# A change to a kernel

A Trainium2 kernel in Tile for eight cores. Each change is traced through the code before it is run; then its result is given, and at the end why.

## The inputs

From the reference program:

~~~python
D_MODEL = 2048
BATCH = 1
SEQ = 256
DEPTH = 2
CONV_DIM = D_MODEL // 2
CONV_GROUPS = 8
CONV_GROUP_DIM = CONV_DIM // CONV_GROUPS
CONV_WIDTH = 31
CONV_PAD = (CONV_WIDTH - 1) // 2
SGU_DIM = D_MODEL // 2
SGU_HEADS = 8
SGU_HEAD_DIM = SGU_DIM // SGU_HEADS
CHUNK = 128
IN_DIM = 2 * CONV_DIM + 2 * SGU_DIM
MIX_DIM = CONV_DIM + SGU_DIM
FNET_GROUPS = 8
FNET_GROUP_DIM = D_MODEL // FNET_GROUPS
D_FF = ((8 * D_MODEL + 3 * 256 - 1) // (3 * 256)) * 256
N_EVEN = (DEPTH + 1) // 2
N_ODD = DEPTH // 2
RMS_EPS = 1e-6
LN_EPS = 1e-5
kernel_name = "hybrid_conv_sgu_fnet_encoder"
_first_inputs = setup_float32
_narrow_inputs = setup_float32
~~~

The reference program's inputs, by name, type and shape, before any split over the cores:

~~~text
x: bfloat16 [1, 256, 2048]
mix_norm_g: bfloat16 [2, 2048]
ffn_norm_g: bfloat16 [2, 2048]
final_norm_g: bfloat16 [2048]
ab_w_in: bfloat16 [1, 2048, 4096]
conv_dw_w: bfloat16 [1, 31, 1024]
conv_dw_b: bfloat16 [1, 1024]
conv_ln_g: bfloat16 [1, 1024]
conv_ln_b: bfloat16 [1, 1024]
sgu_ln_g: bfloat16 [1, 1024]
sgu_ln_b: bfloat16 [1, 1024]
sgu_w: bfloat16 [1, 8, 128, 128]
sgu_b: bfloat16 [1, 8, 128]
ab_w_out: bfloat16 [1, 2048, 2048]
fnet_w_out: bfloat16 [1, 2048, 2048]
fnet_b_out: bfloat16 [1, 2048]
ffn_w_gate: bfloat16 [2, 2048, 5632]
ffn_w_up: bfloat16 [2, 2048, 5632]
ffn_w_down: bfloat16 [2, 5632, 2048]
~~~

## The kernel

This version passes the check below. Lines that stand in the diff are not repeated here, as marked.

~~~python
import ml_dtypes
import numpy as np
import concourse.bass as bass
from concourse import mybir
AF = mybir.ActivationFunctionType
OP = mybir.AluOpType
AX = mybir.AxisListType
BF = mybir.dt.bfloat16
F32 = mybir.dt.float32
PSUM = bass.MemoryType.PSUM
G8 = [list(range(8))]
RMS_EPS = 1e-6
LN_EPS = 1e-5
D = 2048
FS = 704
def input_shard_spec():
    m = ("core_a", "core_b", "hbm")
    return {
        "conv_dw_w": (None, None, m),
        "conv_dw_b": (None, m),
        "conv_ln_g": (None, m),
        "conv_ln_b": (None, m),
        "sgu_ln_g": (None, m),
        "sgu_ln_b": (None, m),
        "sgu_w": (None, m, None, None),
        "sgu_b": (None, m, None),
        "ab_w_out": (None, None, m),
        "fnet_w_out": (None, None, m),
        "fnet_b_out": (None, m),
        "ffn_w_gate": (None, None, m),
        "ffn_w_up": (None, None, m),
        "ffn_w_down": (None, m, None),
    }
def _tables():
    ident = np.eye(128)
    center = 0.5 * (np.eye(128) - 1.0 / 128)
    n = np.arange(256)
    ang = 2 * np.pi * np.outer(n, n) / 256
    c, s = np.cos(ang) / 16, np.sin(ang) / 16
    dft = np.concatenate([c, s, -s], axis=1).reshape(2, 128, 768).transpose(1, 0, 2)
    return (
        np.concatenate([ident, center], axis=1).astype(ml_dtypes.bfloat16),
        np.ascontiguousarray(dft).astype(ml_dtypes.bfloat16),
    )
def kernel(tc, ins, outs):
    nc = tc.nc
    ins = {k: v[tuple(slice(None) for _ in v.shape)] for k, v in ins.items()}
    PE, ACT, DVE, POOL, SP = nc.tensor, nc.scalar, nc.vector, nc.gpsimd, nc.sync
    out = outs[0][0]
    x = ins["x"][0]
    t_id, t_dft = _tables()
    d_id = nc.inline_tensor(t_id, "tab_id")
    d_dft = nc.inline_tensor(t_dft, "tab_dft")
    pid = SP.partition_id()
    import contextlib
    with contextlib.ExitStack() as es:
        def pool(name, **kw):
            return es.enter_context(tc.tile_pool(name=name, bufs=1, **kw))
        cst = pool("cst")
        wts = pool("wts")
        act = pool("act")
        rcv = pool("rcv")
        tmp = es.enter_context(tc.tile_pool(name="tmp", bufs=2))
        pm = es.enter_context(tc.tile_pool(name="pm", bufs=6, space=PSUM))
        pq = es.enter_context(tc.tile_pool(name="pq", bufs=2, space=PSUM))
        def mmps(name="mm"):
# ... lines 67 to 142 stand in the diff
            ("x1a", [128, 8, 256], BF), ("x1b", [128, 8, 256], BF), ("f0a", [128, 8, 1], F32), ("f0b", [128, 8, 1], F32),
            ("p0a", [128, 8, 256], BF), ("p0b", [128, 8, 256], BF), ("m1", [128, 8, 2], F32),
            ("f1a", [128, 8, 1], F32), ("f1b", [128, 8, 1], F32),
            ("oa", [128, 8, 258], BF), ("ob", [128, 8, 258], BF),
        ):
            R[name] = rcv.tile(shape, dt, name="r_" + name)
        extra = {"fya": "yc", "fyb": "ys", "x3a": "x1a", "x3b": "x1b", "p1a": "p0a", "p1b": "p0b"}
        cc = es.enter_context(tc.collective(
            replica_groups=G8, shared_outs=[t[:] for t in R.values()], sems=len(R) + len(extra)))
        sem = dict(zip([*R, *extra], cc.sems))
        for k, v in extra.items():
            R[k] = R[v]
        def xchg(name, src, kind="repeat"):
            pat = "R p f -> S p R f" if kind == "repeat" else "R p S f -> S p R f"
            inc = cc.remote_dma_broadcast_einops(R[name][:], src, remote_sem=sem[name], **{kind: pat})
            cc.wait_inc(sem[name], inc, acquire=[R[name][:]])
# ... lines 159 to 234 stand in the diff
                PE.matmul(ps[:, 0:256], lhsT=wi[g][:, k, :], rhs=xT[:, k, :], start=(k == 0), stop=(k == 15))
# ... lines 236 to 244 stand in the diff
                PE.matmul(pv[:, h * 128:(h + 1) * 128], lhsT=xT[:, k, h * 128:(h + 1) * 128], rhs=wi[3][:, k, :],
                          start=(k == 0), stop=(k == 15))
# ... lines 247 to 284 stand in the diff
        sm = act.tile([128, 2], F32, name="sm2")
        DVE.tensor_tensor(out=sm[:], in0=ss[:, 0:2], in1=ss[:, 0:2], op=OP.mult)
        sv = act.tile([128, 2], F32, name="sv")
# ... lines 288 to 320 stand in the diff
            DVE.tensor_scalar(s[:], s[:], 1.0 / D, RMS_EPS, OP.mult, OP.add)
            rsqrt(o, s[:])
        def r_bcast(name):
            r = tmp.tile([128, 1], F32, name="rr")
            stat_r(r[:], name, 1)
            dg = tmp.tile([128, 128], F32, name="dgf")
            DVE.tensor_scalar(dg[:], ident, r[:], None, OP.mult)
            ps = smps()
            PE.matmul(ps[:, 0:128], lhsT=ones[:], rhs=dg[:], start=True, stop=True)
# ... lines 330 to 383 stand in the diff
                        ms = [q * 2 + j, 8 + q * 2 + j]
                        for b, m in zip(banks, ms):
                            for k in range(5):
                                PE.matmul(b[:, j * 128:(j + 1) * 128], lhsT=wdm[k][:, m * 128:(m + 1) * 128],
                                          rhs=hT[:, h, k, :], start=(k == 0), stop=False)
                        for i, b in enumerate(banks):
# ... lines 390 to 435 stand in the diff
                n = 0
                for t in range(2):
                    for part in range(2):
                        PE.matmul(ps[:, m * 128:(m + 1) * 128],
                                  lhsT=uv[:, t, part * 256 + m * 128:part * 256 + (m + 1) * 128],
                                  rhs=dft[:, t, part * 512 + h * 128:part * 512 + (h + 1) * 128],
# ... lines 442 to 481 stand in the diff
            s = tmp.tile([128, 1], F32, name="fs")
            DVE.tensor_reduce(s[:], ro[:, :, 256:258], axis=AX.XY, op=OP.add)
            DVE.tensor_scalar(s[:], s[:], 1.0 / D, RMS_EPS, OP.mult, OP.add)
            rf = tmp.tile([128, 1], F32, name="rf")
            rsqrt(rf[:], s[:])
            ot = tmp.tile([128, 8, 256], BF, name="ot", tag="big")
            DVE.tensor_scalar(ot[:, 0:5, :], ro[:, 0:5, 0:256], rf[:], None, OP.mult)
            ACT.activation(ot[:, 5:8, :], ro[:, 5:8, 0:256], AF.Copy, scale=rf[:])
            SP.dma_start(out=out[h * 128:(h + 1) * 128, :], in_=ot[:].rearrange("p r f -> p (r f)"))
~~~

## The check

Each version is built for the chip and then run in the instruction-level simulator with its race detector on. The run must end, and the outputs must be finite and agree with the reference within bounds. A version can fail by a data race, a semaphore race, a deadlock, NaN or inf, wrong values, a read of memory that it has not written, or a refusal by the build. The simulator fills memory that was never written with NaN and refuses most reads of bytes that still belong to an earlier tile. Tile gives a tile its slot at its first write; tiles of one tag take their slots in the order in which the code first writes them, while other ready work may be reordered; a deadlock over slots is found when the kernel is built.

## Change 1, to the kernel above

~~~diff
--- before.py
+++ after.py
@@ -67,76 +67,82 @@
             return pm.tile([128, 512], F32, name=name, tag="mm")
         def smps(name="sm"):
             return pq.tile([128, 512], F32, name=name, tag="sm")
+        es.enter_context(tc.manual_schedule())
+        dep_info = mybir.DependencyInfo(mybir.DependencyClass.Sync, mybir.DependencyReason.DATA)
+        gate = [None]
+        def load(o, i):
+            d = SP.dma_start(out=o, in_=i)
+            if gate[0] is not None:
+                tc.add_manual_dep(d.ins, gate[0].ins.name, dep_info, reason="exchange first")
+            return d
         xh = [act.tile([128, D], BF, name=f"xh{h}", tag=f"pm{h}") for h in range(2)]
         idt = cst.tile([128, 256], BF, name="idt")
-        rows = cst.tile([64, 128], BF, name="rows")
+        rowa = cst.tile([47, 128], BF, name="rowa")
+        rowb = cst.tile([13, 128], BF, name="rowb")
+        row1 = cst.tile([1, 768], BF, name="row1")
+        sw = cst.tile([128, 128], BF, name="sw")
+        ACT.dma_start(out=rowa[0:16], in_=ins["mix_norm_g"][0].rearrange("(n p) -> n p", p=128))
+        ACT.dma_start(out=rowa[16:47], in_=ins["conv_dw_w"][0])
+        SP.dma_start(out=idt[:], in_=d_id[:])
         for h in range(2):
             SP.dma_start(out=xh[h][:], in_=x[h * 128:(h + 1) * 128, :])
-        ACT.dma_start(out=idt[:], in_=d_id[:])
         ident, center = idt[:, 0:128], idt[:, 128:256]
-        pa = ACT.partition_id()
-        r16 = lambda ap: ap.rearrange("(n p) -> n p", p=128)
-        ACT.dma_start(out=rows[0:16], in_=r16(ins["mix_norm_g"][0]))
-        ACT.dma_start(out=rows[31:62], in_=ins["conv_dw_w"][0])
         wi = [wts.tile([128, 16, 128], BF, name=f"wi{g}", tag=f"wi{g}") for g in range(4)]
         wsrc = ins["ab_w_in"][0].rearrange("(n p) f -> p n f", p=128)
-        for g in (1, 0, 3, 2):
+        def load_wi(g):
             for hh in range(2):
-                SP.dma_start(
-                    out=wi[g][:, hh * 8:hh * 8 + 8, :],
-                    in_=wsrc[:, hh * 8:hh * 8 + 8, bass.ds(pid * 128 + 1024 * g, 128)])
-        ACT.dma_start(out=rows[16:18], in_=ins["mix_norm_g"][1:2, bass.ds(pa * 256, 256)].rearrange("a (n p) -> (a n) p", p=128))
-        ACT.dma_start(out=rows[18:20], in_=ins["ffn_norm_g"][0:1, bass.ds(pa * 256, 256)].rearrange("a (n p) -> (a n) p", p=128))
-        ACT.dma_start(out=rows[20:22], in_=ins["ffn_norm_g"][1:2, bass.ds(pa * 256, 256)].rearrange("a (n p) -> (a n) p", p=128))
-        ACT.dma_start(out=rows[22:24], in_=ins["fnet_b_out"][0].rearrange("(n p) -> n p", p=128))
-        ACT.dma_start(out=rows[24:26], in_=ins["final_norm_g"][0:256].rearrange("(n p) -> n p", p=128))
-        ACT.dma_start(out=rows[26:27], in_=ins["conv_dw_b"])
-        ACT.dma_start(out=rows[27:28], in_=ins["conv_ln_g"])
-        ACT.dma_start(out=rows[28:29], in_=ins["conv_ln_b"])
-        ACT.dma_start(out=rows[29:30], in_=ins["sgu_ln_g"])
-        ACT.dma_start(out=rows[30:31], in_=ins["sgu_ln_b"])
-        sw = cst.tile([128, 128], BF, name="sw")
-        ACT.dma_start(out=sw[:], in_=ins["sgu_w"][0, 0])
-        row1 = cst.tile([1, 512], BF, name="row1")
-        ACT.dma_start(out=row1[:, 0:128], in_=ins["sgu_b"][0])
-        ACT.dma_start(out=row1[:, 128:256], in_=ins["sgu_ln_b"])
+                load(wi[g][:, hh * 8:hh * 8 + 8, :],
+                     wsrc[:, hh * 8:hh * 8 + 8, bass.ds(pid * 128 + 1024 * g, 128)])
+        own = lambda ap: ap[:, bass.ds(pid * 256, 256)].rearrange("a (n p) -> (a n) p", p=128)
+        load_wi(1)
+        load(sw[:], ins["sgu_w"][0, 0])
+        load(row1[:, 0:128], ins["sgu_b"][0])
+        load(row1[:, 128:256], ins["sgu_ln_b"])
+        load_wi(0)
+        load(rowb[6:7], ins["conv_dw_b"])
+        load(rowb[7:8], ins["conv_ln_g"])
+        load(rowb[8:9], ins["conv_ln_b"])
+        load(rowb[9:10], ins["sgu_ln_g"])
+        load_wi(3)
+        load(rowb[0:2], own(ins["mix_norm_g"][1:2]))
+        load(rowb[2:4], own(ins["ffn_norm_g"][0:1]))
+        load(rowb[4:6], own(ins["ffn_norm_g"][1:2]))
+        load_wi(2)
         fg = ins["final_norm_g"].rearrange("(a d) -> a d", a=1)
-        ACT.dma_start(out=row1[:, 256:512], in_=fg[:, bass.ds(pa * 256, 256)])
+        load(row1[:, 256:512], fg[:, bass.ds(pid * 256, 256)])
+        load(row1[:, 512:768], ins["fnet_b_out"])
+        load(rowb[10:13], ins["conv_dw_w"][0, 0:3])
         xo = act.tile([128, 2, 256], BF, name="xo")
-        ACT.dma_start(out=xo[:], in_=x.rearrange("(h p) f -> p h f", p=128)[:, :, bass.ds(pa * 256, 256)])
+        load(xo[:], x.rearrange("(h p) f -> p h f", p=128)[:, :, bass.ds(pid * 256, 256)])
+        def load_sq(w, key):
+            for hh in range(2):
+                load(w[:, hh * 8:hh * 8 + 8, :],
+                     ins[key][0].rearrange("(n p) f -> p n f", p=128)[:, hh * 8:hh * 8 + 8, :])
         wo = wts.tile([128, 16, 256], BF, name="wo")
-        for hh in range(2):
-            SP.dma_start(out=wo[:, hh * 8:hh * 8 + 8, :],
-                         in_=ins["ab_w_out"][0].rearrange("(n p) f -> p n f", p=128)[:, hh * 8:hh * 8 + 8, :])
-        def load_gu(l):
-            w = wts.tile([128, 16, 2 * FS], BF, name=f"gu{l}", tag="gu")
-            srcs = [ins[k][l].rearrange("(n p) f -> p n f", p=128) for k in ("ffn_w_gate", "ffn_w_up")]
-            for j, s in enumerate(srcs):
-                for lo, hi in ((0, 256), (256, 640)):
-                    for hh in range(2):
-                        SP.dma_start(out=w[:, hh * 8:hh * 8 + 8, j * 640 + lo:j * 640 + hi], in_=s[:, hh * 8:hh * 8 + 8, lo:hi])
-            for j, s in enumerate(srcs):
-                SP.dma_start(out=w[:, :, 1280 + 64 * j:1344 + 64 * j], in_=s[:, :, 640:704])
-            return w
-        def load_d(l):
-            w = [wts.tile([128, D], BF, name=f"wd{l}_{k}", tag=f"wi{k}" if l == 1 and k < 4 else f"wd{l}_{k}") for k in range(5)]
-            wt = wts.tile([128, D // 2], BF, name=f"wdt{l}")
+        load_sq(wo, "ab_w_out")
+        gus, wds = {}, {}
+        for l in range(2):
+            gus[l] = (wts.tile([128, 16, 2, 256], BF, name=f"gua{l}", tag="gua"),
+                      wts.tile([128, 16, 2, 448], BF, name=f"gub{l}", tag="gub"))
+            wds[l] = ([wts.tile([128, D], BF, name=f"wd{l}_{k}", tag=f"wi{k}" if l == 1 and k < 4 else f"wd{l}_{k}") for k in range(5)],
+                      wts.tile([128, D // 2], BF, name=f"wdt{l}"))
+        def load_gu(l, lo, hi, js=(0, 1), hhs=(0, 1)):
+            for j in js:
+                s = ins[("ffn_w_gate", "ffn_w_up")[j]][l].rearrange("(n p) f -> p n f", p=128)
+                for hh in hhs:
+                    k = slice(hh * 8, hh * 8 + 8)
+                    o = gus[l][0][:, k, j, lo:hi] if hi <= 256 else gus[l][1][:, k, j, lo - 256:hi - 256]
+                    load(o, s[:, k, lo:hi])
+        def load_d(l, ks, tail=True):
             s = ins["ffn_w_down"][l]
-            for k in range(5):
-                SP.dma_start(out=w[k][:], in_=s[k * 128:(k + 1) * 128, :])
-            SP.dma_start(out=wt[0:64, :], in_=s[640:704, 0:1024])
-            SP.dma_start(out=wt[64:128, :], in_=s[640:704, 1024:2048])
-            return w, wt
-        gu0 = load_gu(0)
-        wd0 = load_d(0)
+            for k in ks:
+                load(wds[l][0][k][:], s[k * 128:(k + 1) * 128, :])
+            if tail:
+                load(wds[l][1][0:64, :], s[640:704, 0:1024])
+                load(wds[l][1][64:128, :], s[640:704, 1024:2048])
+        load_gu(0, 0, 256, js=(0,))
         dft = cst.tile([128, 2, 768], BF, name="dft")
-        SP.dma_start(out=dft[:], in_=d_dft[:])
         wf = wts.tile([128, 16, 256], BF, name="wf")
-        for hh in range(2):
-            SP.dma_start(out=wf[:, hh * 8:hh * 8 + 8, :],
-                         in_=ins["fnet_w_out"][0].rearrange("(n p) f -> p n f", p=128)[:, hh * 8:hh * 8 + 8, :])
-        wd1 = load_d(1)
-        gu1 = load_gu(1)
         R = {}
         for name, shape, dt in (
             ("yc", [128, 8, 256], BF), ("ys", [128, 8, 256], BF), ("sst", [128, 8, 4], F32),
@@ -159,76 +165,60 @@
         ones = cst.tile([128, 128], F32, name="ones")
         onesb = cst.tile([128, 128], BF, name="onesb")
         nhalf = cst.tile([128, 4], F32, name="nhalf")
-        POOL.memset(ones[:], 1.0)
-        POOL.memset(onesb[:], 1.0)
-        POOL.memset(nhalf[:], -0.5)
         ypad = act.tile([128, 286], BF, name="ypad")
-        POOL.memset(ypad[:], 0.0)
+        DVE.memset(ones[:], 1.0)
+        DVE.memset(onesb[:], 1.0)
+        DVE.memset(nhalf[:], -0.5)
+        DVE.memset(ypad[:], 0.0)
         dum = cst.tile([1, 8], F32, name="dum")
-        ACT.activation(dum[:], nhalf[0:1, 0:4].broadcast_to([1, 8]) if False else ones[0:1, 0:8], AF.Gelu)
+        ACT.activation(dum[:], ones[0:1, 0:8], AF.Gelu)
+        def rsqrt(o, v):
+            POOL.tensor_tensor(out=o, in0=v, in1=nhalf[:, 0:v.shape[-1]], op=OP.pow)
         psc = smps()
-        PE.matmul(psc[:, 0:62], lhsT=rows[0:62, :], rhs=ident[0:62, 0:62], start=True, stop=True)
-        col = cst.tile([128, 62], F32, name="col")
-        DVE.tensor_copy(col[:], psc[:, 0:62])
-        def rsqrt(o, v):
-            n = v.shape[-1]
-            POOL.tensor_tensor(out=o, in0=v, in1=nhalf[:, 0:n], op=OP.pow)
+        PE.matmul(psc[:, 0:47], lhsT=rowa[:], rhs=ident[0:47, 0:47], start=True, stop=True)
+        cola = cst.tile([128, 47], F32, name="cola")
+        colt = cst.tile([128, 31], BF, name="colt")
+        DVE.tensor_copy(cola[:], psc[:, 0:47])
+        DVE.tensor_copy(colt[:], psc[:, 16:47])
+        cm = act.tile([128, 31, 128], BF, name="cm")
+        def build_cm(lo, hi):
+            n = hi - lo
+            DVE.tensor_tensor(out=cm[:, lo:hi, :], in0=center.unsqueeze(1).broadcast_to([128, n, 128]),
+                              in1=colt[:, lo:hi].unsqueeze(2).broadcast_to([128, n, 128]), op=OP.mult)
+        build_cm(0, 8)
         xT = act.tile([128, 16, 256], BF, name="xT")
         st0 = act.tile([128, 2], F32, name="st0")
         rs0 = act.tile([128, 2], F32, name="rs0")
         v0 = act.tile([128, 2], F32, name="v0")
+        psT = {}
         for h in range(2):
             jk = tmp.tile([128, D], BF, name="jk", tag="big")
-            if h == 0:
-                ACT.activation(jk[:], xh[h][:], AF.Square, accum_out=st0[:, h:h + 1])
-            else:
-                DVE.scalar_tensor_tensor(jk[:], xh[h][:], 1.0, xh[h][:], OP.mult, OP.mult, accum_out=st0[:, h:h + 1])
-            DVE.tensor_scalar(v0[:, h:h + 1], st0[:, h:h + 1], 1.0 / D, RMS_EPS, OP.mult, OP.add)
-            rsqrt(rs0[:, h:h + 1], v0[:, h:h + 1])
-            dg = tmp.tile([128, 128], BF, name="dg")
-            DVE.tensor_scalar(dg[:], ident, rs0[:, h:h + 1], None, OP.mult)
+            ACT.activation(jk[:], xh[h][:], AF.Square, accum_out=st0[:, h:h + 1])
+        for h in range(2):
             for b in range(4):
-                ps = mmps()
+                ps = psT[h, b] = mmps()
                 for j in range(4):
                     PE.matmul(ps[:, j * 128:(j + 1) * 128], lhsT=xh[h][:, (b * 4 + j) * 128:(b * 4 + j + 1) * 128],
-                              rhs=dg[:], start=True, stop=True)
-                if b % 2 == 0:
+                              rhs=ident, start=True, stop=True)
+                if (h, b) in ((1, 2), (1, 3)):
+                    for j in range(4):
+                        ACT.activation(xT[:, b * 4 + j, h * 128:(h + 1) * 128], ps[:, j * 128:(j + 1) * 128],
+                                       AF.Copy, scale=cola[:, b * 4 + j:b * 4 + j + 1])
+                else:
                     DVE.tensor_tensor(
                         out=xT[:, b * 4:b * 4 + 4, h * 128:(h + 1) * 128],
                         in0=ps[:].rearrange("p (a b) -> p a b", a=4),
-                        in1=col[:, b * 4:b * 4 + 4].unsqueeze(2).broadcast_to([128, 4, 128]), op=OP.mult)
-                else:
-                    for j in range(4):
-                        ACT.activation(xT[:, b * 4 + j, h * 128:(h + 1) * 128], ps[:, j * 128:(j + 1) * 128],
-                                       AF.Copy, scale=col[:, b * 4 + j:b * 4 + j + 1])
-        cm = act.tile([128, 31, 128], BF, name="cm")
-        for k in range(31):
-            (POOL if k % 3 else DVE).tensor_scalar(cm[:, k, :], center, col[:, 31 + k:32 + k], None, OP.mult)
-        psb = smps()
-        bcol = cst.tile([128, 1], BF, name="bcol")
-        DVE.tensor_scalar(bcol[:], col[:, 26:27], 2.0, None, OP.mult)
-        PE.matmul(psb[0:1, 0:128], lhsT=bcol[:], rhs=center, start=True, stop=True)
-        brow = cst.tile([1, 128], BF, name="brow")
-        DVE.tensor_copy(brow[:], psb[0:1, 0:128])
-        pst = smps()
-        PE.matmul(pst[:, 0:128], lhsT=sw[:], rhs=ident, start=True, stop=True)
-        swT = cst.tile([128, 128], BF, name="swT")
-        DVE.tensor_copy(swT[:], pst[:, 0:128])
-        pss = smps()
-        PE.matmul(pss[0:1, 0:128], lhsT=onesb[:, 0:1], rhs=swT[:], start=True, stop=True)
-        srow = cst.tile([1, 128], F32, name="srow")
-        DVE.tensor_copy(srow[:], pss[0:1, 0:128])
-        lbrow = cst.tile([1, 128], F32, name="lbrow")
-        DVE.tensor_copy(lbrow[:], row1[:, 128:256])
-        psB = smps()
-        PE.matmul(psB[:, 0:128], lhsT=onesb[0:1, :], rhs=row1[:, 0:128], start=True, stop=False)
-        PE.matmul(psB[:, 0:128], lhsT=lbrow[:], rhs=srow[:], start=False, stop=True)
-        sbias = cst.tile([128, 128], F32, name="sbias")
-        DVE.tensor_copy(sbias[:], psB[:, 0:128])
-        psg = smps()
-        PE.matmul(psg[:, 0:256], lhsT=onesb[0:1, :], rhs=row1[:, 256:512], start=True, stop=True)
-        gfin = cst.tile([128, 256], F32, name="gfin")
-        DVE.tensor_copy(gfin[:], psg[:, 0:256])
+                        in1=cola[:, b * 4:b * 4 + 4].unsqueeze(2).broadcast_to([128, 4, 128]), op=OP.mult)
+        DVE.tensor_scalar(v0[:], st0[:], 1.0 / D, RMS_EPS, OP.mult, OP.add)
+        rsqrt(rs0[:], v0[:])
+        rb0 = act.tile([128, 256], F32, name="rb0")
+        psr = smps()
+        for h in range(2):
+            dg = tmp.tile([128, 128], F32, name="dgf")
+            DVE.tensor_scalar(dg[:], ident, rs0[:, h:h + 1], None, OP.mult)
+            PE.matmul(psr[:, h * 128:(h + 1) * 128], lhsT=ones[:], rhs=dg[:], start=True, stop=True)
+        DVE.tensor_copy(rb0[:], psr[:, 0:256])
+        build_cm(8, 20)
         def zT(g):
             ps = mmps()
             for k in range(16):
@@ -236,9 +226,16 @@
             return ps
         pg = zT(1)
         th = act.tile([128, 256], F32, name="th")
-        ACT.activation(th[:], pg[:, 0:256], AF.Tanh, scale=0.5)
+        DVE.tensor_tensor(out=th[:], in0=pg[:, 0:256], in1=rb0[:], op=OP.mult)
+        ACT.activation(th[:], th[:], AF.Tanh, scale=0.5)
+        DVE.scalar_tensor_tensor(th[:], th[:], 1.0, rb0[:], OP.add, OP.mult)
+        build_cm(20, 31)
+        pst = smps()
+        PE.matmul(pst[:, 0:128], lhsT=sw[:], rhs=ident, start=True, stop=True)
+        swT = cst.tile([128, 128], BF, name="swT")
+        DVE.tensor_copy(swT[:], pst[:, 0:128])
         pa_ = zT(0)
-        DVE.scalar_tensor_tensor(ypad[:, 15:271], th[:], 1.0, pa_[:, 0:256], OP.add, OP.mult)
+        DVE.tensor_tensor(out=ypad[:, 15:271], in0=pa_[:, 0:256], in1=th[:], op=OP.mult)
         pv = mmps()
         for h in range(2):
             for k in range(16):
@@ -247,38 +244,54 @@
         vg = act.tile([128, 256], F32, name="vg")
         sst = act.tile([128, 4], F32, name="sst")
         for h in range(2):
-            ACT.activation(vg[:, h * 128:(h + 1) * 128], pv[:, h * 128:(h + 1) * 128], AF.Gelu, accum_out=sst[:, h:h + 1])
+            hs = slice(h * 128, (h + 1) * 128)
+            ACT.activation(vg[:, hs], pv[:, hs], AF.Gelu, scale=rs0[:, h:h + 1], accum_out=sst[:, h:h + 1])
             jk = tmp.tile([128, 128], F32, name="jk2")
-            DVE.scalar_tensor_tensor(jk[:], vg[:, h * 128:(h + 1) * 128], 1.0, vg[:, h * 128:(h + 1) * 128],
-                                     OP.mult, OP.mult, accum_out=sst[:, 2 + h:3 + h])
+            DVE.scalar_tensor_tensor(jk[:], vg[:, hs], 1.0, vg[:, hs], OP.mult, OP.mult, accum_out=sst[:, 2 + h:3 + h])
         xchg("sst", sst[:])
-        pc = mmps()
-        for h in range(2):
-            for k in range(31):
-                PE.matmul(pc[:, h * 128:(h + 1) * 128], lhsT=ypad[:, h * 128 + k:h * 128 + k + 128], rhs=cm[:, k, :],
-                          start=(k == 0), stop=False)
-            PE.matmul(pc[:, h * 128:(h + 1) * 128], lhsT=onesb[0:1, :], rhs=brow[:], start=False, stop=True)
+        psc2 = smps()
+        PE.matmul(psc2[:, 0:13], lhsT=rowb[:], rhs=ident[0:13, 0:13], start=True, stop=True)
+        colb = cst.tile([128, 13], F32, name="colb")
+        DVE.tensor_copy(colb[:], psc2[:, 0:13])
+        gh = cst.tile([128, 2], F32, name="gh")
+        DVE.tensor_scalar(gh[:], colb[:, 7:9], 0.5, None, OP.mult)
+        bcol = cst.tile([128, 1], BF, name="bcol")
+        DVE.tensor_scalar(bcol[:], colb[:, 6:7], 2.0, None, OP.mult)
+        psb = smps()
+        PE.matmul(psb[0:1, 0:128], lhsT=bcol[:], rhs=center, start=True, stop=True)
+        PE.matmul(psb[0:1, 128:256], lhsT=onesb[:, 0:1], rhs=swT[:], start=True, stop=True)
+        brow = cst.tile([1, 128], BF, name="brow")
+        DVE.tensor_copy(brow[:], psb[0:1, 0:128])
+        srow = cst.tile([1, 128], F32, name="srow")
+        DVE.tensor_copy(srow[:], psb[0:1, 128:256])
+        lbrow = cst.tile([1, 128], F32, name="lbrow")
+        DVE.tensor_copy(lbrow[:], row1[:, 128:256])
+        pc = [mmps(), mmps()]
         xc = act.tile([128, 256], BF, name="xc")
-        cst_ = act.tile([128, 2], F32, name="cst_")
+        cs = act.tile([128, 2], F32, name="cs")
         crs = act.tile([128, 2], F32, name="crs")
         cv = act.tile([128, 2], F32, name="cv")
-        DVE.tensor_copy(xc[:], pc[:, 0:256])
-        for h in range(2):
+        cdgs = []
+        for h in range(2):
+            hs = slice(h * 128, (h + 1) * 128)
+            for k in range(31):
+                PE.matmul(pc[h][:, 0:128], lhsT=ypad[:, h * 128 + k:h * 128 + k + 128], rhs=cm[:, k, :],
+                          start=(k == 0), stop=False)
+            PE.matmul(pc[h][:, 0:128], lhsT=onesb[0:1, :], rhs=brow[:], start=False, stop=True)
             jk = tmp.tile([128, 128], BF, name="jk3")
-            ACT.activation(jk[:], pc[:, h * 128:(h + 1) * 128], AF.Square, accum_out=cst_[:, h:h + 1])
-        DVE.tensor_scalar(cv[:], cst_[:], 1.0 / 128, LN_EPS, OP.mult, OP.add)
-        rsqrt(crs[:], cv[:])
-        pt = mmps()
-        for h in range(2):
+            ACT.activation(jk[:], pc[h][:, 0:128], AF.Square, accum_out=cs[:, h:h + 1])
+            DVE.tensor_copy(xc[:, hs], pc[h][:, 0:128])
+            DVE.tensor_scalar(cv[:, h:h + 1], cs[:, h:h + 1], 1.0 / 128, LN_EPS, OP.mult, OP.add)
+            rsqrt(crs[:, h:h + 1], cv[:, h:h + 1])
             dg = tmp.tile([128, 128], BF, name="dg")
-            DVE.tensor_scalar(dg[:], ident, crs[:, h:h + 1], None, OP.mult)
-            PE.matmul(pt[:, h * 128:(h + 1) * 128], lhsT=xc[:, h * 128:(h + 1) * 128], rhs=dg[:], start=True, stop=True)
-        pu = zT(2)
-        uT = act.tile([128, 256], BF, name="uT")
-        ACT.activation(uT[:], pu[:, 0:256], AF.Gelu)
-        yc = act.tile([128, 256], BF, name="yc")
-        ACT.activation(yc[:], pt[:, 0:256], AF.Silu, scale=col[:, 27:28], bias=col[:, 28:29])
-        xchg("yc", yc[:])
+            cdgs.append(dg)
+            if h == 0:
+                DVE.tensor_scalar(dg[:], ident, crs[:, h:h + 1], None, OP.mult)
+        psB = smps()
+        PE.matmul(psB[:, 0:128], lhsT=onesb[0:1, :], rhs=row1[:, 0:128], start=True, stop=False)
+        PE.matmul(psB[:, 0:128], lhsT=lbrow[:], rhs=srow[:], start=False, stop=True)
+        sbias = cst.tile([128, 128], F32, name="sbias")
+        ACT.copy(out=sbias[:], in_=psB[:, 0:128])
         ss = act.tile([128, 4], F32, name="ss")
         DVE.tensor_reduce(ss[:], R["sst"][:].rearrange("p r f -> p f r"), axis=AX.X, op=OP.add)
         DVE.tensor_scalar(ss[:], ss[:], 1.0 / 1024, None, OP.mult)
@@ -288,33 +301,60 @@
         DVE.scalar_tensor_tensor(sv[:], ss[:, 2:4], LN_EPS, sm[:], OP.add, OP.subtract)
         srs = act.tile([128, 2], F32, name="srs")
         rsqrt(srs[:], sv[:])
+        DVE.tensor_scalar(cdgs[1][:], ident, crs[:, 1:2], None, OP.mult)
+        pt = mmps()
+        PE.matmul(pt[:, 0:128], lhsT=xc[:, 0:128], rhs=cdgs[0][:], start=True, stop=True)
+        pu = zT(2)
+        PE.matmul(pt[:, 128:256], lhsT=xc[:, 128:256], rhs=cdgs[1][:], start=True, stop=True)
+        yc = act.tile([128, 256], BF, name="yc")
+        qh = act.tile([128, 256], F32, name="qh")
+        tq = act.tile([128, 256], F32, name="tq")
+        ACT.activation(tq[:], pt[:, 0:256], AF.Tanh, scale=gh[:, 0:1], bias=gh[:, 1:2])
+        DVE.tensor_scalar(qh[:], pt[:, 0:256], gh[:, 0:1], gh[:, 1:2], OP.mult, OP.add)
+        DVE.scalar_tensor_tensor(yc[:], tq[:], 1.0, qh[:], OP.add, OP.mult)
+        xchg("yc", yc[:])
         vn = act.tile([128, 256], BF, name="vn")
         pmx = mmps()
+        us = act.tile([128, 256], F32, name="us")
+        uT = act.tile([128, 256], BF, name="uT")
+        DVE.tensor_tensor(out=us[:], in0=pu[:, 0:256], in1=rb0[:], op=OP.mult)
+        ACT.activation(uT[:], us[:], AF.Gelu)
         for h in range(2):
             DVE.tensor_scalar(vn[:, h * 128:(h + 1) * 128], vg[:, h * 128:(h + 1) * 128],
                               ss[:, h:h + 1], srs[:, h:h + 1], OP.subtract, OP.mult)
             PE.matmul(pmx[:, h * 128:(h + 1) * 128], lhsT=vn[:, h * 128:(h + 1) * 128], rhs=swT[:], start=True, stop=True)
         mx = act.tile([128, 256], F32, name="mx")
         DVE.scalar_tensor_tensor(mx[:].rearrange("p (h q) -> p h q", h=2), pmx[:, 0:256].rearrange("p (h q) -> p h q", h=2),
-                                 col[:, 29:30], sbias[:].unsqueeze(1).broadcast_to([128, 2, 128]), OP.mult, OP.add)
+                                 colb[:, 9:10], sbias[:].unsqueeze(1).broadcast_to([128, 2, 128]), OP.mult, OP.add)
         ys = act.tile([128, 256], BF, name="ys")
-        DVE.tensor_tensor(out=ys[:], in0=mx[:], in1=uT[:], op=OP.mult)
+        gate[0] = DVE.tensor_tensor(out=ys[:], in0=mx[:], in1=uT[:], op=OP.mult)
         xchg("ys", ys[:])
-        xf = [act.tile([128, 2, 2, 128], F32, name=f"xf{l}") for l in range(3)]
+        load_gu(0, 0, 256, js=(1,))
+        ACT.activation(dum[:], ones[0:1, 0:8], AF.Silu)
         HN = ("a", "b")
-        def send_normed(l, h, gcol, xres, stat_name, xname):
+        hi = act.tile([128, 2, 2, 128], BF, name="hi")
+        lo = act.tile([128, 2, 2, 128], BF, name="lo")
+        hi2 = act.tile([128, 2, 2, 128], BF, name="hi2", tag="xc2")
+        lo2 = act.tile([128, 2, 2, 128], BF, name="lo2", tag="vn2")
+        v3 = lambda ap: ap.rearrange("p (m t) -> p m t", m=2)
+        def send_normed(h, gcol, ps, xname):
             msg = tmp.tile([128, 2, 128], BF, name="msg")
-            for m in range(2):
-                ACT.activation(msg[:, m, :], xres[:, m, h, :], AF.Copy, scale=col[:, gcol + m:gcol + m + 1])
+            last = DVE.tensor_tensor(out=msg[:], in0=v3(ps[:, 0:256]),
+                                     in1=colb[:, gcol:gcol + 2].unsqueeze(2).broadcast_to([128, 2, 128]), op=OP.mult)
             xchg(xname, msg[:].rearrange("p m t -> p (m t)"))
             sq = tmp.tile([128, 2, 128], BF, name="sq")
-            DVE.tensor_tensor(out=sq[:], in0=xres[:, :, h, :], in1=xres[:, :, h, :], op=OP.mult)
+            ACT.activation(sq[:], v3(ps[:, 0:256]), AF.Square)
+            return sq, last
+        def send_stat(h, sq, stat_name):
             ps = smps()
             for m in range(2):
                 PE.matmul(ps[:, 0:1], lhsT=sq[:, m, :], rhs=onesb[:, 0:1], start=(m == 0), stop=(m == 1))
             sc = tmp.tile([128, 1], F32, name="sc")
             DVE.tensor_copy(sc[:], ps[:, 0:1])
             xchg(stat_name, sc[:])
+        def split(h, hi, lo, ps):
+            ACT.copy(out=hi[:, h], in_=v3(ps[:, 0:256]))
+            DVE.tensor_tensor(out=lo[:, h], in0=v3(ps[:, 0:256]), in1=hi[:, h], op=OP.subtract)
         def stat_r(o, name, n):
             s = tmp.tile([128, n], F32, name="str")
             DVE.tensor_reduce(s[:], R[name][:].rearrange("p r f -> p f r"), axis=AX.X, op=OP.add)
@@ -330,54 +370,78 @@
             rb = tmp.tile([128, 128], F32, name="rb")
             DVE.tensor_copy(rb[:], ps[:, 0:128])
             return rb
-        for h in range(2):
-            ps = mmps()
-            for m in range(2):
+        px, sqs = [], []
+        for h in range(2):
+            ps = mmps()
+            px.append(ps)
+            for m in range(2):
+                ms = slice(m * 128, (m + 1) * 128)
+                PE.matmul(ps[:, ms], lhsT=xo[:, h, ms], rhs=ident, start=True, stop=False)
                 for k in range(16):
                     src = R["yc"][:, k, h * 128:(h + 1) * 128] if k < 8 else R["ys"][:, k - 8, h * 128:(h + 1) * 128]
-                    PE.matmul(ps[:, m * 128:(m + 1) * 128], lhsT=wo[:, k, m * 128:(m + 1) * 128], rhs=src,
-                              start=(k == 0), stop=False)
-                PE.matmul(ps[:, m * 128:(m + 1) * 128], lhsT=xo[:, h, m * 128:(m + 1) * 128], rhs=ident, start=False, stop=True)
-            DVE.tensor_copy(xf[0][:, :, h, :], ps[:, 0:256].rearrange("p (m t) -> p m t", m=2))
-            send_normed(0, h, 18, xf[0], "f0" + HN[h], "x1" + HN[h])
-        def ffn(l, xr, fr, pr, gu, wd):
-            wdm, wdt = wd
+                    PE.matmul(ps[:, ms], lhsT=wo[:, k, ms], rhs=src, start=False, stop=(k == 15))
+            sq, gate[0] = send_normed(h, 2, ps, "x1" + HN[h])
+            sqs.append(sq)
+        for h in range(2):
+            send_stat(h, sqs[h], "f0" + HN[h])
+            split(h, hi, lo, px[h])
+        load_gu(0, 256, 512)
+        load_gu(0, 512, 704)
+        load_d(0, range(5))
+        load(dft[:], d_dft[:])
+        load_sq(wf, "fnet_w_out")
+        load_d(1, (0, 1), tail=False)
+        def ffn(l, xr, fr, pr):
+            ga, gb = gus[l]
+            wdm, wdt = wds[l]
             hT = act.tile([128, 2, 6, 128], BF, name=f"hT{l}", tag="cm")
-            for h in range(2):
-                rb = None
-                xg = R[xr + HN[h]]
-                for fb in range(6):
-                    ps = mmps()
-                    if fb < 5:
+            rbs = {}
+            pend = []
+            def evac(fb, h, ps):
+                if h not in rbs:
+                    rbs[h] = r_bcast(fr + HN[h])
+                rb = rbs[h]
+                if fb < 5:
+                    gs = tmp.tile([128, 2, 128], F32, name="gs")
+                    DVE.tensor_tensor(out=gs[:], in0=v3(ps[:, 0:256]),
+                                      in1=rb[:].unsqueeze(1).broadcast_to([128, 2, 128]), op=OP.mult)
+                    sg = tmp.tile([128, 128], F32, name="sg")
+                    ACT.activation(sg[:], gs[:, 0, :], AF.Silu)
+                    DVE.tensor_tensor(out=hT[:, h, fb, :], in0=sg[:], in1=gs[:, 1, :], op=OP.mult)
+                else:
+                    gs = tmp.tile([128, 128], F32, name="gst")
+                    for p, q in zip(ps, (slice(0, 64), slice(64, 128))):
+                        DVE.tensor_tensor(out=gs[q, :], in0=p[q, 0:128], in1=rb[q, :], op=OP.mult)
+                    sg = tmp.tile([128, 128], F32, name="sgt")
+                    ACT.activation(sg[64:128, :], gs[0:64, :], AF.Silu)
+                    DVE.tensor_tensor(out=hT[64:128, h, 5, :], in0=sg[64:128, :], in1=gs[64:128, :], op=OP.mult)
+                    ACT.copy(out=hT[0:64, h, 5, :], in_=hT[64:128, h, 5, :])
+            for fbs in ((0, 1), (2, 3), (4, 5)):
+                for h in range(2):
+                    xg = R[xr + HN[h]]
+                    for fb in fbs:
+                        ps = mmps()
+                        if fb == 5:
+                            ps2 = mmps()
+                            for k in range(16):
+                                xk = xg[:, k // 2, (k % 2) * 128:(k % 2) * 128 + 128]
+                                PE.matmul(ps[0:64, 0:128], lhsT=gb[:, k, 0, 384:448], rhs=xk, start=(k == 0), stop=(k == 15))
+                                PE.matmul(ps2[64:128, 0:128], lhsT=gb[:, k, 1, 384:448], rhs=xk, start=(k == 0), stop=(k == 15))
+                            evac(fb, h, (ps, ps2))
+                            continue
                         for j in range(2):
                             for k in range(16):
-                                PE.matmul(ps[:, j * 128:(j + 1) * 128],
-                                          lhsT=gu[:, k, j * 640 + fb * 128:j * 640 + fb * 128 + 128],
+                                if fb < 2:
+                                    w = ga[:, k, j, fb * 128:fb * 128 + 128]
+                                else:
+                                    w = gb[:, k, j, fb * 128 - 256:fb * 128 - 128]
+                                PE.matmul(ps[:, j * 128:(j + 1) * 128], lhsT=w,
                                           rhs=xg[:, k // 2, (k % 2) * 128:(k % 2) * 128 + 128],
                                           start=(k == 0), stop=(k == 15))
-                    else:
-                        for k in range(16):
-                            PE.matmul(ps[:, 0:128], lhsT=gu[:, k, 1280:1408],
-                                      rhs=xg[:, k // 2, (k % 2) * 128:(k % 2) * 128 + 128],
-                                      start=(k == 0), stop=(k == 15))
-                    if rb is None:
-                        rb = r_bcast(fr + HN[h])
-                    if fb < 5:
-                        gs = tmp.tile([128, 2, 128], F32, name="gs")
-                        DVE.tensor_tensor(out=gs[:], in0=ps[:, 0:256].rearrange("p (j t) -> p j t", j=2),
-                                          in1=rb[:].unsqueeze(1).broadcast_to([128, 2, 128]), op=OP.mult)
-                        sg = tmp.tile([128, 128], F32, name="sg")
-                        ACT.activation(sg[:], gs[:, 0, :], AF.Silu)
-                        DVE.tensor_tensor(out=hT[:, h, fb, :], in0=sg[:], in1=gs[:, 1, :], op=OP.mult)
-                    else:
-                        gs = tmp.tile([128, 128], F32, name="gst")
-                        DVE.tensor_tensor(out=gs[:], in0=ps[:, 0:128], in1=rb[:], op=OP.mult)
-                        sg = tmp.tile([128, 128], F32, name="sgt")
-                        ACT.activation(sg[64:128, :], gs[0:64, :], AF.Silu)
-                        DVE.tensor_tensor(out=hT[64:128, h, 5, :], in0=sg[64:128, :], in1=gs[64:128, :], op=OP.mult)
-                        ACT.copy(out=hT[0:64, h, 5, :], in_=hT[64:128, h, 5, :])
+                        evac(fb, h, ps)
+            lasts = []
             for h in range(2):
-                msg = act.tile([128, 16, 128], BF, name=f"pm{h}", tag=f"pm{h}")
+                msg = act.tile([128, 16, 128], BF, name=f"pm{l}{h}", tag=f"pm{h}")
                 for q in range(4):
                     banks = [mmps(), mmps()]
                     for j in range(2):
@@ -390,46 +454,47 @@
                             c = (q * 2 + j) * 128
                             PE.matmul(b[:, j * 128:(j + 1) * 128], lhsT=wdt[i * 64:(i + 1) * 64, c:c + 128],
                                       rhs=hT[i * 64:(i + 1) * 64, h, 5, :], start=False, stop=True)
-                    for i, b in enumerate(banks):
-                        m = i * 8 + q * 2
-                        dst = msg[:, m:m + 2, :]
-                        srcv = b[:, 0:256].rearrange("p (m t) -> p m t", m=2)
-                        if i == 0:
-                            ACT.copy(out=dst, in_=srcv)
-                        else:
-                            DVE.tensor_copy(dst, srcv)
+                    m = q * 2
+                    ACT.copy(out=msg[:, m:m + 2, :], in_=v3(banks[0][:, 0:256]))
+                    last = DVE.tensor_copy(msg[:, 8 + m:10 + m, :], v3(banks[1][:, 0:256]))
                 xchg(pr + HN[h], msg[:].rearrange("p (s m) t -> p s (m t)", s=8), kind="rearrange")
-        ffn(0, "x1", "f0", "p0", gu0, wd0)
+            return last
+        gate[0] = ffn(0, "x1", "f0", "p0")
+        load_gu(1, 0, 256, js=(0,))
         cdg = cst.tile([128, 2, 512], BF, name="cdg")
         for m in range(2):
-            POOL.tensor_scalar(cdg[:, m, :], dft[:, m, 0:512], col[:, 16 + m:17 + m], None, OP.mult)
-        x2b = act.tile([128, 2, 2, 128], BF, name="x2b", tag="th")
+            DVE.tensor_scalar(cdg[:, m, :], dft[:, m, 0:512], colb[:, m:m + 1], None, OP.mult)
         st1 = act.tile([128, 2], F32, name="st1")
-        for h in range(2):
-            ps = mmps()
+        px, sqs = [], []
+        for h in range(2):
+            ps = mmps()
+            px.append(ps)
+            for t in (hi, lo):
+                PE.matmul(ps[:, 0:256], lhsT=ident, rhs=t[:, h].rearrange("p m t -> p (m t)"), start=(t is hi), stop=False)
             for r in range(8):
-                PE.matmul(ps[:, 0:256], lhsT=ident, rhs=R["p0" + HN[h]][:, r, :], start=(r == 0), stop=(r == 7))
-            DVE.tensor_tensor(out=xf[1][:, :, h, :], in0=ps[:, 0:256].rearrange("p (m t) -> p m t", m=2),
-                              in1=xf[0][:, :, h, :], op=OP.add)
+                PE.matmul(ps[:, 0:256], lhsT=ident, rhs=R["p0" + HN[h]][:, r, :], start=False, stop=(r == 7))
             sq = tmp.tile([128, 2, 128], BF, name="sq")
-            DVE.tensor_tensor(out=sq[:], in0=xf[1][:, :, h, :], in1=xf[1][:, :, h, :], op=OP.mult)
-            ACT.copy(out=x2b[:, :, h, :], in_=xf[1][:, :, h, :])
+            ACT.activation(sq[:], v3(ps[:, 0:256]), AF.Square)
+            DVE.tensor_copy(hi2[:, h], v3(ps[:, 0:256]))
             pz = smps()
             for m in range(2):
                 PE.matmul(pz[:, 0:1], lhsT=sq[:, m, :], rhs=onesb[:, 0:1], start=(m == 0), stop=(m == 1))
-            DVE.tensor_copy(st1[:, h:h + 1], pz[:, 0:1])
+            gate[0] = DVE.tensor_copy(st1[:, h:h + 1], pz[:, 0:1])
         xchg("m1", st1[:])
+        load_gu(1, 0, 256, js=(1,))
         uv = act.tile([128, 2, 512], BF, name="uv", tag="xT")
         puv = []
         for h in range(2):
             ps = mmps()
             for m in range(2):
-                PE.matmul(ps[:], lhsT=x2b[:, m, h, :], rhs=cdg[:, m, :], start=(m == 0), stop=(m == 1))
+                PE.matmul(ps[:], lhsT=hi2[:, h, m, :], rhs=cdg[:, m, :], start=(m == 0), stop=(m == 1))
             puv.append(ps)
+            DVE.tensor_tensor(out=lo2[:, h], in0=v3(px[h][:, 0:256]), in1=hi2[:, h], op=OP.subtract)
         r1 = act.tile([128, 2], F32, name="r1")
         stat_r(r1[:], "m1", 2)
         DVE.tensor_scalar(uv[:, 0, :], puv[0][:], r1[:, 0:1], None, OP.mult)
         ACT.activation(uv[:, 1, :], puv[1][:], AF.Copy, scale=r1[:, 1:2])
+        px = []
         for h in range(2):
             ps = mmps()
             for m in range(2):
@@ -442,40 +507,55 @@
                                   start=(n == 0), stop=(n == 3))
                         n += 1
             fm = tmp.tile([128, 256], BF, name="fm")
-            DVE.tensor_copy(fm[:], ps[:, 0:256])
+            gate[0] = DVE.tensor_copy(fm[:], ps[:, 0:256])
             xchg("fy" + HN[h], fm[:])
-        for h in range(2):
-            ps = mmps()
+        load_gu(1, 256, 704, js=(0,), hhs=(0,))
+        for h in range(2):
+            ps = mmps()
+            px.append(ps)
+            for m in range(2):
+                ms = slice(m * 128, (m + 1) * 128)
+                PE.matmul(ps[:, ms], lhsT=row1[:, 512 + m * 128:640 + m * 128], rhs=onesb[0:1, :], start=True, stop=False)
+                for t in (hi2, lo2):
+                    PE.matmul(ps[:, ms], lhsT=ident, rhs=t[:, h, m, :], start=False, stop=False)
+        sqs = []
+        for h in range(2):
+            ps = px[h]
             fr = R["fy" + HN[h]]
             for m in range(2):
+                ms = slice(m * 128, (m + 1) * 128)
                 for k in range(16):
-                    PE.matmul(ps[:, m * 128:(m + 1) * 128], lhsT=wf[:, k, m * 128:(m + 1) * 128],
-                              rhs=fr[:, k // 2, (k % 2) * 128:(k % 2) * 128 + 128], start=(k == 0), stop=(k == 15))
-                DVE.scalar_tensor_tensor(xf[2][:, m, h, :], ps[:, m * 128:(m + 1) * 128], col[:, 22 + m:23 + m],
-                                         xf[1][:, m, h, :], OP.add, OP.add)
-            send_normed(1, h, 20, xf[2], "f1" + HN[h], "x3" + HN[h])
-        xhi = act.tile([128, 2, 2, 128], BF, name="xhi", tag="vg")
-        xlo = act.tile([128, 2, 2, 128], BF, name="xlo", tag="mx")
-        for h in range(2):
-            POOL.tensor_copy(xhi[:, :, h, :], xf[2][:, :, h, :])
-            POOL.tensor_tensor(out=xlo[:, :, h, :], in0=xf[2][:, :, h, :], in1=xhi[:, :, h, :], op=OP.subtract)
-        ffn(1, "x3", "f1", "p1", gu1, wd1)
+                    PE.matmul(ps[:, ms], lhsT=wf[:, k, ms],
+                              rhs=fr[:, k // 2, (k % 2) * 128:(k % 2) * 128 + 128], start=False, stop=(k == 15))
+            sq, gate[0] = send_normed(h, 4, ps, "x3" + HN[h])
+            sqs.append(sq)
+        for h in range(2):
+            send_stat(h, sqs[h], "f1" + HN[h])
+            split(h, hi, lo, px[h])
+        load_gu(1, 256, 704, js=(0,), hhs=(1,))
+        load_gu(1, 256, 704, js=(1,))
+        load_d(1, (2, 3, 4))
+        psg = smps()
+        PE.matmul(psg[:, 0:256], lhsT=onesb[0:1, :], rhs=row1[:, 256:512], start=True, stop=True)
+        gfin = cst.tile([128, 256], F32, name="gfin")
+        DVE.tensor_copy(gfin[:], psg[:, 0:256])
+        ffn(1, "x3", "f1", "p1")
         for h in range(2):
             ps = mmps()
             pr = R["p1" + HN[h]]
             for m in range(2):
-                PE.matmul(ps[:, m * 128:(m + 1) * 128], lhsT=xhi[:, m, h, :], rhs=ident, start=True, stop=False)
-                PE.matmul(ps[:, m * 128:(m + 1) * 128], lhsT=xlo[:, m, h, :], rhs=ident, start=False, stop=False)
+                ms = slice(m * 128, (m + 1) * 128)
+                for t in (hi, lo):
+                    PE.matmul(ps[:, ms], lhsT=t[:, h, m, :], rhs=ident, start=(t is hi), stop=False)
                 for r in range(8):
-                    PE.matmul(ps[:, m * 128:(m + 1) * 128], lhsT=pr[:, r, m * 128:(m + 1) * 128], rhs=ident,
-                              start=False, stop=(r == 7))
+                    PE.matmul(ps[:, ms], lhsT=pr[:, r, ms], rhs=ident, start=False, stop=(r == 7))
             om = tmp.tile([128, 258], BF, name="om")
             jk = tmp.tile([128, 256], BF, name="jk4")
             sc = tmp.tile([128, 1], F32, name="sc")
             ACT.activation(jk[:], ps[:, 0:256], AF.Square, accum_out=sc[:])
+            DVE.tensor_tensor(out=om[:, 0:256], in0=ps[:, 0:256], in1=gfin[:], op=OP.mult)
             DVE.tensor_copy(om[:, 256:257], sc[:])
             DVE.tensor_tensor(out=om[:, 257:258], in0=sc[:], in1=om[:, 256:257], op=OP.subtract)
-            DVE.tensor_tensor(out=om[:, 0:256], in0=ps[:, 0:256], in1=gfin[:], op=OP.mult)
             xchg("o" + HN[h], om[:])
         for h in range(2):
             ro = R["o" + HN[h]]
~~~

### Trace

**1. Inventory, in diff order.**
- Loads: `tc.manual_schedule()` plus a `gate`. `rows` becomes `rowa[47]`, `rowb[13]` and `row1[1,768]`. `gu` splits into tags `gua` and `gub`. Most DMAs go to SP.
- Front: memsets move to DVE; `cola`, `colt`, `build_cm`; transposes use plain `ident`; new `rb0`.
- Gating and SGU: `rs0`/`rb0` are applied after the projections.
- Conv: two `pc` banks, and Silu becomes Tanh arithmetic.
- Residual: `xf` gives way to `hi`/`lo` and `hi2`/`lo2`, added inside PSUM through `ident`.
- `ffn`: blocks in pairs over both halves; the tail uses two banks.
- FNet output: `px` banks are pre-filled with bias and residual, then `wf` is accumulated in a second loop.
- Final: `gfin` is built late, and `hi`/`lo` replace `xhi`/`xlo`.

**2. Small rows.** Are all 13 rows of `rowb` written before `lhsT=rowb[:]`? The loads cover 0:2, 2:4, 4:6, 6, 7, 8, 9 and `rowb[10:13]`, which is filler from `conv_dw_w`. `rowa` has 0:16 and 16:47, 31 taps. `row1` has 0:128, 128:256, 256:512 and 512:768. Column uses: `colb[:, 0:2]` is mix norm 1, 2:4 ffn norm 0, 4:6 ffn norm 1, 6 the conv bias, 7:9 the conv LN pair, 9 `sgu_ln_g`. Every reader uses the matching index, so nothing unwritten is read.

**3. Weight tiles.** `gua` is 16·2·256·2 = 16384 bytes and `gub` 16·2·448·2 = 28672, together 45056, the same as the old 16·1408·2. `load_gu(0,256,512)` writes `gub` 0:256 and `(512,704)` writes 256:448. For layer 1, `gub` is covered by j=0/hh=0, then j=0/hh=1, then j=1 with both hh. In `ffn`, fb=2 reads 0:128, fb=4 reads 256:384 and fb=5 reads 384:448. All are loaded. `load_d(1,(0,1))` takes `wi0` and `wi1` after `zT(1)` and `zT(0)` in code order; `(2,3,4)` comes later still.

**4. Slots in written order.** Does any tag need more live tiles than it has? The eight `psT` tiles pass through six slots, each read straight after its four matmuls. In the conv part `dg` has two live tiles (`cdgs`) in two slots. In `ffn`, `rbs` holds two `rb` in two slots. `sqs` holds two `sq`. At FNet, two `px` and two `puv` occupy four of six `mm` slots. Each gate is an instruction written before the loads that follow it, so taken as load-after-gate it makes no cycle. No deadlock appears.

**5. Deferred normalisation.** `xT` now carries the gain only. `zT` results are [feature, token], and `rb0` is the token factor along the free axis: ones.T @ diag(rs0). `th` becomes (1+tanh(r·g/2))·r, then times `pa_`. `pv` is [token, feature], so `scale=rs0[:, h:h + 1]` is per partition, as needed. `us` is `pu*rb0`. The algebra agrees with the old form.

**6. Conv.** Silu(z) = z/2·(1+tanh(z/2)); `gh` is half of gain and bias, and `qh` and `tq` both use it. `pc[h]` runs k=0 with start, then to k=30, and the `brow` matmul closes it. In `psb` two single matmuls use columns 0:128 and 128:256, each with start. The second clears bits but not data, as the Trainium skill's PSUM page states, and nothing is added later. Both results survive.

**7. First residual bank.** For h=0, m=0: `xo` with start=True on 0:128, then k=0..15 without start, stop at 15. Only then does m=1 issue start=True on 128:256. The m=0 group is complete before its bits are cleared, so its data stands.

**8. FFN.** For fb=0, the j=0 group ends at k=15 before the j=1 group starts. At fb=5 the two open groups lie in separate tiles `ps` and `ps2`, hence separate banks. DVE's `p[q, 0:128]` has one PSUM input and `rb[q, :]` in SBUF, which is legal. In the down projection, j=0 is closed by the `wdt` matmul before j=1. After it, the p0 sum puts `hi` with start=True over 0:256, then `lo` and eight `R` terms, as a single group. All sound.

**9. FNet output bank.** The pre-fill is:
`PE.matmul(ps[:, ms], lhsT=row1[...], rhs=onesb[0:1, :], start=True, stop=False)`
then `hi2` and `lo2` with `start=False, stop=False`. Does the group of m=0 stay open while m=1 begins in the same bank? By hand, h=0:
- m=0: bias with start=True on columns 0:128; the bank's bits are cleared and those of 0:128 set. `hi2` and `lo2` add. Columns 0:128 hold bias + x2.
- m=1: bias with start=True on columns 128:256 of the same 2 KiB tile, on all 128 partitions. The bits of the whole bank are cleared, 0:128 included; then 128:256 is set. `hi2` and `lo2` add there.

h=1 repeats this in its own bank. The second loop then issues, for m=0, k=0, `lhsT=wf[:, k, ms] ... start=False`. The bits of 0:128 are clear, so this matmul overwrites bias + x2 and sets the bits. k=1..15 add. The result for m=0 is the `wf` product alone. For m=1, k=0 finds its bits set and adds properly.

The Trainium skill's PSUM page says exactly this: two groups open in one bank and quadrant cannot both use the start flag; the first loses its partial sum, with no error raised. PE completes its matmuls in program order, and under either order of the two pre-fills one group would lose its seed, so timing cannot save it.

**10. Consequence.** `send_normed(h, 4, ps, ...)` sends a message whose first 128 features lack residual and bias. `sq`, hence `f1`, uses the same wrong values, and `split` stores them in `hi`/`lo`, which feed the output. On each core 128 of 256 features lose the whole stream up to layer 1. The values are finite, and the loss is far beyond rounding.

**11. Remaining places.** The final loop closes m=0 at r=7 before m=1 starts. `psg` reads `row1[:, 256:512]`, loaded early. The shared receive buffers: `x3a` is sent only after `fya` came from all cores, and each core sends `fya` after its `ffn(0)` reads of `x1a`. Which engine `xchg` issues on is not printed.

**12. Weighing.** One certain fault stands: the cleared bits of the m=0 half in step 9, on every schedule. No earlier refusal, deadlock or unwritten read was found. The forecast is a run that ends with finite outputs that disagree with the reference.

Verdict before the run: it gives wrong values (chance of passing: 4 in 100).

### Result

The version was refused by the build.

~~~text
ValueError: Not enough space for pool "tmp" with 22.375 kb per partition, max_allocated=0 in MemoryType.SB. There was 20.3125 kb per partition left
Pool allocated at kernel.py:74
~~~

## Trying a fix

The message says `tmp` needs 22.375 kb per partition and 20.3125 kb is left. The printed `tmp` tiles, padded to 32 bytes, sum to 11456 bytes, times two buffers 22912, which is 22.375 kb. The shortage is 2112 bytes. Change 1 gives `hi`, `lo`, `hi2` and `lo2` four tags of their own in `act`, 1024 bytes each; formerly `x2b`, `xhi` and `xlo` reused `th`, `vg` and `mx`. Three of the new tiles moved onto those tags return 3072 bytes. They fit exactly, and the old tiles are last read before the new ones' first writes, so no load or working buffer is lost. The second start flag that step 9 found is mended too: one start spans both halves of each `px` bank.

~~~diff
--- before.py
+++ after.py
@@ -333,7 +333,7 @@
         ACT.activation(dum[:], ones[0:1, 0:8], AF.Silu)
         HN = ("a", "b")
-        hi = act.tile([128, 2, 2, 128], BF, name="hi")
-        lo = act.tile([128, 2, 2, 128], BF, name="lo")
-        hi2 = act.tile([128, 2, 2, 128], BF, name="hi2", tag="xc2")
+        hi = act.tile([128, 2, 2, 128], BF, name="hi", tag="vg")
+        lo = act.tile([128, 2, 2, 128], BF, name="lo", tag="mx")
+        hi2 = act.tile([128, 2, 2, 128], BF, name="hi2", tag="th")
         lo2 = act.tile([128, 2, 2, 128], BF, name="lo2", tag="vn2")
         v3 = lambda ap: ap.rearrange("p (m t) -> p m t", m=2)
@@ -514,9 +514,9 @@
             ps = mmps()
             px.append(ps)
+            for t in (hi2, lo2):
+                PE.matmul(ps[:, 0:256], lhsT=ident, rhs=t[:, h].rearrange("p m t -> p (m t)"), start=(t is hi2), stop=False)
             for m in range(2):
                 ms = slice(m * 128, (m + 1) * 128)
-                PE.matmul(ps[:, ms], lhsT=row1[:, 512 + m * 128:640 + m * 128], rhs=onesb[0:1, :], start=True, stop=False)
-                for t in (hi2, lo2):
-                    PE.matmul(ps[:, ms], lhsT=ident, rhs=t[:, h, m, :], start=False, stop=False)
+                PE.matmul(ps[:, ms], lhsT=row1[:, 512 + m * 128:640 + m * 128], rhs=onesb[0:1, :], start=False, stop=False)
         sqs = []
         for h in range(2):
~~~

The three tags leave 23872 bytes for the 22912 of `tmp`, 960 to spare. `vg`, `mx` and `th` are read for the last time before `hi`, `lo` and `hi2` are first written, so no cycle over slots arises. In each FNet bank the only start now covers columns 0:256, and every later matmul adds. What remains is a fault that the refused build hid, such as a race in the exchanges whose issue is not wholly printed, or rounding; a pass is likelier than not. Chance of passing: 72 in 100.

The patched version stopped with an error in the simulator.

~~~text
concourse.bass_interp.WorkerFailure: Worker process crashed during simulation: 1 (exit code 1), 2 (exit code 1), 5 (exit code 1), 6 (exit code 1), 7 (exit code 1), 8 (exit code 1)
Worker 1 raised RuntimeError: I-1493: start=False matmul into mm_1467 outside an open accumulation group in that PSUM bank (none started, already stopped, or the data belongs to another group): missing start=True?
(The other workers' errors are in this exception's `raised`, and on stderr.)
~~~

### A second try, on top of the first

The run shows that the shortage in `tmp` is gone, and that the first patch of the FNet bank fell short. It opened one group over 0:256 but left the stop at k=15 of each half. The numbers fit, if each tile and matmul takes one number: `mm_1467` is `px[0]`, its four seeds are 1468 to 1471, the second tile and its seeds 1472 to 1476, and the `wf` matmuls of m=0 are 1477 to 1492, the last with stop. I-1493 is then m=1, k=0, with `start=False` into the group just stopped. The seeds of 128 columns were accepted, so the group must only stay open until m=1, k=15. That keeps the pre-fill ahead of the exchange, which moving the seeds into this loop would give up.

~~~diff
--- before.py
+++ after.py
@@ -527,5 +527,5 @@
                 for k in range(16):
                     PE.matmul(ps[:, ms], lhsT=wf[:, k, ms],
-                              rhs=fr[:, k // 2, (k % 2) * 128:(k % 2) * 128 + 128], start=False, stop=(k == 15))
+                              rhs=fr[:, k // 2, (k % 2) * 128:(k % 2) * 128 + 128], start=False, stop=(m == 1 and k == 15))
             sq, gate[0] = send_normed(h, 4, ps, "x3" + HN[h])
             sqs.append(sq)
~~~

Each FNet bank now has one start, at the first `hi2` matmul, and one stop, at m=1, k=15, with every matmul between them adding. `send_normed` and `split` read the bank only after both halves, so no read falls inside the open group. Space and slots do not change. The other printed groups either start and stop on the same columns or close before the next starts. What remains is a race or a wrong value in the part of the run not yet reached. Chance of passing: 82 in 100.

The patched version passed the check.

The run confirms that the space suffices and that one group per `px` bank passes; the first patch's run had the start edit without the stop edit and was refused for it, no run kept change 1's two starts per bank with the space mended, and the patched version was not run on a chip. The patch cures the fault and keeps the pre-fill; it gives up separate slots, so `hi`, `lo` and `hi2` wait for the last reads of `vg`, `mx` and `th`. `tag="vn2"` on `lo2` still names no other printed tile.

## Why change 1 failed

The pools share one partition budget. Before the change its last claimant, `tmp`, was protected by 800 spare bytes. The tags of `tmp` cost the same before and after; the growth is in the pools ahead of it:
- `act` loses three `xf` tiles (6144 bytes) and gains eight tiles of 1024, among them `rb0`, `qh`, `tq` and `us`: net +2048.
- `cst` gains 256 (`rowa` and `rowb` for `rows`), 512 (`row1`), 64 (`cola`, `colt`, `colb` for `col`) and 32 (`gh`): +864.

That is 2912 bytes, more than the spare.

The second error came from the first patch, which joined both halves into one group. The simulator takes these `start=False` matmuls only inside an open group, and a stop on one half closes the whole of it. On the chip a stop flag has no effect, so this last edit matters to the check alone.

On a chip. The build refuses this version, so no program exists and nothing reaches a chip.

The trace in hindsight. Step 12 wrote "No earlier refusal, deadlock or unwritten read was found", yet no step added up space outside the weights. Step 3 compared only `gua` and `gub` with the old tile, rightly 45056 bytes each way, and stopped there. Step 1 listed `hi`/`lo` and `hi2`/`lo2` without asking what they cost. `tag="xc2"` and `tag="vn2"` look like reuse, but no other printed tile has either tag.

The total could be formed: `cst` 12224, `wts` 106496, `act` 40160, `rcv` 33152 and `tmp` 22912 make 214944 bytes. The SBUF page of the Trainium skill gives about 208 KiB usable, 212992 bytes. The message puts the limit slightly lower: the 192032 bytes of the four pools ahead of `tmp` and the 20800 left make 212832, which gives the shortage of 2112.

Step 9's second fault follows from the rule for the written-bits, but no run computed values with its lines unpatched, since the patched version replaced the two starts per bank by one. It would come later in any case: the build stops first, so step 12's forecast of a run that ends was false.

To carry over. When a change adds, drops, resizes or retags tiles in a nearly full kernel, add every tag in bytes with its rounding and `bufs`, and check that each `tag=` meant as reuse names a tag that another tile really carries. When two groups of one PSUM bank are joined into one, move the stop as well as the start.
